# A change to a kernel

A Trainium2 kernel in raw Bass. Each change is traced through the code before it is run; then its result is given, and at the end why.

## The inputs

From the reference program:

~~~python
D_MODEL = 1024
BATCH = 1
SEQ = 512
DEPTH = 1
N_META = 16
EPS = 1e-6
ATT_HEADS = 8
ATT_HEAD_DIM = 64
ATT_WIDTH = ATT_HEADS * ATT_HEAD_DIM
Q_BLOCK = 128
HGRN_HEADS = 8
HGRN_K = 128
HGRN_V = 128
HGRN_KEY_WIDTH = HGRN_HEADS * HGRN_K
HGRN_WIDTH = HGRN_HEADS * HGRN_V
HGRN_CHUNK = 64
N_GROUPS = 4
EXPERTS_PER_GROUP = 8
N_EXPERTS = N_GROUPS * EXPERTS_PER_GROUP
TOP_K = 2
EXPERT_FF = 512
MOE_BLOCK = 128
IN_SIZES = (ATT_WIDTH, ATT_WIDTH, ATT_WIDTH, ATT_HEADS, HGRN_KEY_WIDTH, HGRN_KEY_WIDTH, HGRN_WIDTH, HGRN_WIDTH, D_MODEL, D_MODEL)
IN_WIDTH = sum(IN_SIZES)
D_FF = 2816
FOURIER_GROUPS = 8
FOURIER_GROUP_DIM = 64
D_FOURIER = FOURIER_GROUPS * FOURIER_GROUP_DIM
D_SCONV = 512
SCONV_WIDTH = 3
DN_HEADS = 4
DN_HEAD_DIM = 128
D_DN = DN_HEADS * DN_HEAD_DIM
DN_CONV_WIDTH = 3
CHUNK = 64
N_BRANCH = 3
PROJ_SIZES = (D_FOURIER, 3 * D_SCONV, 3 * D_DN, D_DN, 2 * DN_HEADS, 2 * DN_HEADS, N_BRANCH * D_MODEL)
_drawn_inputs = setup_inputs
def setup_inputs(seed=0):
    out = dict(first_inputs(seed))
    for name, value in second_inputs(seed + 1).items():
        if name != "x":
            out[name + "_2"] = value
    return out
def setup_inputs(seed=0):
    import zlib
    import numpy as np
    out = dict(_drawn_inputs(seed))
    spreads = {}
    factors = {'hgrn_norm_w': 3.416, 'b_router_group': 6.093, 'b_router_expert': 4.662, 'dn_norm_2': 3.91}
    for name, (base, spread) in spreads.items():
        noise = np.random.default_rng([zlib.crc32(name.encode()), seed]).standard_normal(out[name].shape)
        drawn = base * np.exp(spread * noise) if base else spread * noise
        out[name] = jnp.asarray(drawn.astype(out[name].dtype))
    for name, factor in factors.items():
        out[name] = (out[name] * factor).astype(out[name].dtype)
    return out
~~~

## The kernel

This version passes the check below. Parts that the changes do not touch are left out, as marked.

~~~python
from contextlib import ExitStack
import numpy as np
import concourse.bass as bass
from concourse import mybir
F32 = mybir.dt.float32
F32R = mybir.dt.float32r
I32 = mybir.dt.int32
U32 = mybir.dt.uint32
ALU = mybir.AluOpType
ACT = mybir.ActivationFunctionType
AX = mybir.AxisListType.X
MUL, ADD, SUB, MAX = ALU.mult, ALU.add, ALU.subtract, ALU.max
D, NM, S, L = 1024, 16, 512, 528
# ... lines 14 to 34 left out
    at, n = {}, 0
    for name, w in widths.items():
        at[name] = n
# ... lines 38 to 75 left out
    for n, (r0, r1) in enumerate(FOLD):
# ... lines 77 to 85 left out
        self.sem, self.base, self.n, self.engine = sem, base, 0, engine
    def next(self):
        self.n += 1
        return self.sem
# ... lines 90 to 92 left out
    def at(self, n):
        return self.sem, self.base + n
    def last(self):
        return self.sem, self.base + self.n
class Signals:
# ... lines 98 to 121 left out
    def close(self, kept=()):
# ... lines 123 to 125 left out
        self.open = list(kept)
class K:
    def __init__(self, nc, a, out):
        self.nc, self.a, self.out = nc, a, out
        self.P, self.V, self.A, self.G, self.SP = nc.tensor, nc.vector, nc.scalar, nc.gpsimd, nc.sync
        self.sig = Signals(nc)
        self.ps = nc.alloc_psum_tensor("ps", [128, 8, 512], F32).ap()
# ... lines 133 to 147 left out
        self.sq, self.rb = sb("sq", [128, 2, L]), sb("rb", [128, L])
        self.fin, self.eps2 = sb("fing", [128, 2, 8]), sb("eps2", [128, 1])
        self.ones, self.eps, self.warm = sb("o1", [128, 128]), sb("eps", [128, 1]), sb("warm", [128, 1])
# ... lines 151 to 153 left out
    def both(self, name, shape, st=None):
        at = -(-self.nc.sbuf_base // 32) * 32
        x = st.enter_context(self.nc.sbuf_tensor(name, shape, F32)).ap() if st else self.sb(name, shape)
        return x, self.nc.alloc_sbuf_tensor_at(name + "r", shape, F32R, offset=at).ap()
    def at(self, name, shape, offset, dt=F32):
        return self.nc.alloc_sbuf_tensor_at(name, shape, dt, offset=offset).ap()
    def high(self, st, name):
        self.uh = st.enter_context(self.nc.sbuf_tensor(name, [128, 8, L], F32R)).ap()
    def mm(self, out, lhsT, rhs, start, stop):
        return self.P.matmul(out, lhsT, rhs, start=start, stop=stop, skip_group_check=True)
# ... lines 164 to 177 left out
    def give(self, banks, *values):
        for b in banks:
            self.until[b] = values
    def busy(self, b, n):
        self.take(b)
        for _ in range(n):
            self.mm(self.ps[:, b, 0:128], self.ones, self.ones, True, True)
# ... lines 185 to 253 left out
def split(r0, r1):
    return [(r0, r1)] if r1 - r0 <= 512 else [(0, HF), (HF, L)]
# ... lines 256 to 259 left out
def linear(k, b, w, x, r0, r1, first=None):
    for t in range(len(w)):
        if first:
            k.P.wait_ge(*first.at(t + 1))
        for j, (c0, c1) in enumerate(split(r0, r1)):
            ins = k.mm(k.ps[:w[t].shape[-1], b + j, 0:c1 - c0], w[t], x[:, t, c0:c1], t == 0, t == len(w) - 1)
    return ins
def linear3(k, b, w, xh, xl, r0, r1, first=None, at=0):
    wh, wl = w
    n = len(wh)
    for t in range(n):
        if first:
            k.P.wait_ge(*first.at(at + t + 1))
        for p, (w, x) in enumerate(((wh, xh), (wh, xl), (wl, xh))):
            for j, (c0, c1) in enumerate(split(r0, r1)):
                ins = k.mm(k.ps[:, b + j, 0:c1 - c0], w[t], x[t][:, c0:c1],
                           t == 0 and p == 0, t == n - 1 and p == 2)
    return ins
def beside3(k, parts, banks, ws, xh, xl, r0, r1, t):
    ins = []
    k.P.wait_ge(*parts.high.at(t + 1))
    for b, (wh, wl) in zip(banks, ws):
        for p, w in enumerate((wh, wl)):
            for j, (c0, c1) in enumerate(split(r0, r1)):
                k.mm(k.ps[:, b + j, 0:c1 - c0], w[t], xh[t][:, c0:c1], t == 0 and p == 0, False)
    k.P.wait_ge(*parts.low.at(t + 1))
    for b, (wh, wl) in zip(banks, ws):
        for j, (c0, c1) in enumerate(split(r0, r1)):
            i = k.mm(k.ps[:, b + j, 0:c1 - c0], wh[t], xl[t][:, c0:c1], False, t == 7)
        ins.append(i)
    return ins
def first3(k, W, parts, banks, ws, xh, xl, r0, r1):
    cols = list(enumerate(split(r0, r1)))
    k.P.wait_ge(*parts.high.at(1))
    for i, b in enumerate(banks):
        k.P.wait_ge(*W.cast.at(i + 1))
        for j, (c0, c1) in cols:
            k.mm(k.ps[:, b + j, 0:c1 - c0], ws[i][0][0], xh[0][:, c0:c1], True, False)
    k.P.wait_ge(*parts.low.at(1))
    for i, b in enumerate(banks):
        for j, (c0, c1) in cols:
            k.mm(k.ps[:, b + j, 0:c1 - c0], ws[i][0][0], xl[0][:, c0:c1], False, False)
    for i, b in enumerate(banks):
        k.P.wait_ge(*W.rest.at(i + 1))
        for j, (c0, c1) in cols:
            k.mm(k.ps[:, b + j, 0:c1 - c0], ws[i][1][0], xh[0][:, c0:c1], False, False)
def tiles(ap, n):
    return [ap[:, t, :] for t in range(n)]
class Norm:
    def __init__(self, k, r0, gathered=False):
        self.k, self.r0, self.n = k, r0, L - r0
        self.gathered = k.sig.dve("gathered") if gathered else None
        sig = k.sig
        self.square, self.sumsq, self.log, self.root = sig.act("square"), sig.pe("sumsq"), sig.act("log"), sig.act("root")
        self.scaled = sig.dve("scaled")
        self.sigs = [self.square, self.sumsq, self.log, self.root, self.scaled] + ([self.gathered] if gathered else [])
    def table_act(self):
        self.k.table(ACT.Ln)
    def square_act(self, x, m, *values):
        k = self.k
        if m == 0:
            self.table_act()
        after(k.A, *values)
        if m >= 2:
            k.A.wait_ge(*(self.gathered.at(max(m - 2, 1)) if self.gathered else self.sumsq.at(m - 1)))
        k.A.activation(k.sq[:, m % 2, self.r0:L], x[:, m, self.r0:L], ACT.Square).then_inc(self.square.next(), 1)
    def sum_pe(self, m):
# ... lines 327 to 329 left out
        k.P.wait_ge(*self.square.at(m + 1))
        for j, (c0, c1) in enumerate(split(self.r0, L)):
            ins = k.mm(k.ps[:, 6 + j, 0:c1 - c0], k.ones, k.sq[:, m % 2, c0:c1], m == 0, m == 7)
# ... lines 333 to 335 left out
    def gather_dve(self, m):
        k, c = self.k, slice(self.r0, L)
        acc = k.rb[:, 0:self.n]
        k.V.wait_ge(*self.square.at(m + 1))
        if m > 1:
# ... lines 341 to 352 stand in the diff
            k.busy(2 * (k.turn % 3), behind)
    def root_act(self, *values, sums=None):
        k, n = self.k, self.n
        src = k.wide(6) if n > 512 else k.ps[:, 6, 0:n]
        rb = k.rb[:, 0:n]
        k.table(ACT.Ln)
        after(k.A, *values)
        k.A.wait_ge(*(sums or self.sumsq.at(1 if self.gathered else 8)))
# ... lines 361 to 363 left out
        k.A.activation(rb, rb, ACT.Exp, scale=-0.5).then_inc(self.root.next(), 1)
# ... lines 365 to 369 left out
        k.V.scalar_tensor_tensor(out=out[:, m, self.r0:L], in0=x[:, m, self.r0:L], scalar=w[m],
                                 in1=k.rb[:, 0:self.n], op0=MUL, op1=MUL).then_inc(self.scaled.next(), 1)
    def high_act(self, parts, m):
        k, r0 = self.k, self.r0
        parts.high_act(k.uT[:, m, r0:L], k.uh[:, m, r0:L], self.scaled.at(m + 1))
    def low_dve(self, parts, m, *values):
        k, r0 = self.k, self.r0
        parts.low_dve(k.uT[:, m, r0:L], k.uh[:, m, r0:L], k.ul[:, m, r0:L], m, *values)
class Entry:
    def __init__(self, k, r0, gains, y, hi, lo, ahead):
        self.k, self.r0, self.n, self.gains, self.W = k, r0, L - r0, gains, ahead
        self.y, self.hi, self.lo = y, hi, lo
        sig = k.sig
        self.parts = Parts(k, "e")
        self.square, self.log, self.root = sig.act("square"), sig.act("log"), sig.act("root")
        self.gathered, self.sumsq = sig.dve("gathered"), sig.pe("sumsq")
        self.sigs = [self.parts.high, self.parts.low, self.square, self.gathered, self.sumsq, self.log, self.root]
    def high_act(self, m, added):
        k, c = self.k, slice(self.r0, L)
        k.A.wait_ge(*added.at(m + 1))
        k.A.activation(self.hi[:, m, c], k.hT[:, m, c], ACT.Copy, scale=self.gains[m]).then_inc(self.parts.high.next(), 1)
    def low_dve(self, m):
        k, c = self.k, slice(self.r0, L)
        k.V.wait_ge(*self.parts.high.at(m + 1))
        k.V.scalar_tensor_tensor(out=self.lo[:, m, c], in0=k.hT[:, m, c], scalar=self.gains[m],
                                 in1=self.hi[:, m, c].bitcast(F32), op0=MUL, op1=SUB).then_inc(self.parts.low.next(), 1)
    def square_act(self, m):
        k, c = self.k, slice(self.r0, L)
        k.A.activation(self.y[:, m, c], k.hT[:, m, c], ACT.Square).then_inc(self.square.next(), 1)
    def gather_dve(self, m):
        k, y, c = self.k, self.y, slice(self.r0, L)
        k.V.wait_ge(*self.square.at(m + 1))
        if m > 1:
            k.V.wait_ge(*self.gathered.at(m - 1))
        k.V.tensor_tensor(y[:, 0, c], y[:, 0, c], y[:, m, c], ADD).then_inc(self.gathered.next(), 1)
    def between_pe(self, t):
        pass
    def sum_pe(self):
# ... lines 408 to 410 left out
        k.P.wait_ge(*self.gathered.at(7))
        for j, (c0, c1) in enumerate(split(self.r0, L)):
            ins = k.mm(k.ps[:, b + j, 0:c1 - c0], k.ones, self.y[:, 0, c0:c1], True, True)
# ... lines 414 to 417 left out
        rb = k.rb[:, 0:n]
# ... lines 419 to 423 left out
        k.A.activation(rb, rb, ACT.Exp, scale=-0.5).then_inc(self.root.next(), 1)
class Split:
    def __init__(self, k, name):
        self.k, self.place, self.size, self.before = k, [], [], {}
        self.cast, self.rest, self.used = k.sig.act("cast" + name), k.sig.dve("rest" + name), k.sig.pe("used" + name)
# ... lines 429 to 440 left out
    def cast_act(self, i):
        if i < len(self.place):
            self.k.A.wait_ge(*self.k.there(self.place[i]))
            self.k.A.copy(self.halves(i)[0], self.part(i)).then_inc(self.cast.next(), 1)
    def rest_dve(self, i):
        if i < len(self.place):
            self.k.V.wait_ge(*self.cast.at(i + 1))
            high, low = self.halves(i)
            self.k.V.tensor_tensor(low, self.part(i), high.bitcast(F32), SUB).then_inc(self.rest.next(), 1)
    def ahead_act(self, i, d=2):
        j = self.cast.n
        while j <= min(i + d, len(self.place) - 1) and self.place[j] - len(self.k.order) < self.place[i]:
            self.cast_act(j)
            j += 1
        self.before[i] = j
    def ahead_dve(self, i):
        for j in range(self.rest.n, self.before[i]):
            self.rest_dve(j)
# ... lines 459 to 471 left out
        V, h = self.k.V, h.bitcast(F32)
# ... lines 473 to 476 left out
def setup(k):
# ... lines 478 to 488 left out
    k.V.memset(k.ones, 1.0).then_inc(k.set.next(), 1)
    k.V.memset(k.eps, EPS).then_inc(k.set.next(), 1)
    k.join(k.set, k.ld_vec)
class FirstNorm:
    def __init__(self, k):
        self.k, self.n = k, Norm(k, 0)
        self.parts = Parts(k, "u1")
    def act(self, W):
        k = self.k
        for m in range(8):
            self.n.square_act(k.hT, m, k.ld_h[m // 2].last())
        W.cast_act(0)
        W.cast_act(1)
        self.n.root_act()
        for m in range(8):
            self.n.high_act(self.parts, m)
    def pe(self):
        for m in range(8):
            self.n.sum_pe(m)
        self.k.busy(0, 12)
    def dve(self, read, W):
        k = self.k
        W.rest_dve(0)
        W.rest_dve(1)
        for m in range(10):
            if m < 8:
                self.n.scale_dve(k.hT, [k.vec["mix"][:, i:i + 1] for i in range(8)], k.uT, m, k.ld_h[m // 2].last())
            if m >= 2:
                self.n.low_dve(self.parts, m - 2, read.at(m - 1))
class Attention:
    TODO = [(p, j, q) for p in range(4) for j in range(2) for q in range(4)]
    def __init__(self, k, st, norm, parts, oaT):
        self.ahead = None
        self.k, self.norm, self.parts, self.oaT = k, norm, parts, oaT
# ... lines 523 to 526 left out
        self.prob, self.probT = sb("P", [128, 3, L]), sb("PT", [128, 3, 5, 128])
# ... lines 528 to 533 left out
        self.gate_dve, self.ones_set, self.k_out = sig.dve("gate"), sig.dve("ones"), sig.dve("k")
        self.top, self.recip, self.prob_out, self.turn_dve = (sig.dve(n) for n in ("top", "recip", "prob", "turn"))
        self.vd, self.vd_out, self.vturn = k.sq[:, 1, :], sig.act("vd"), sig.pe("vturn")
        self.c_row = [sig.pdma("c0"), sig.pdma("c1")]
        self.sigs = [self.value, self.o_out, self.turn_dve]
        self.W = Split(k, "a")
        k.lend(*k.both("amore", [128, 3, SLOT], st))
        self.bank = {}
# ... lines 542 to 547 left out
    def pe(self):
        k, P = self.k, self.k.P
        P.wait_ge(*k.ld_wf.last())
        self.bank["forget"] = b = k.pair()
        for t in range(8):
            P.wait_ge(*self.norm.scaled.at(t + 1))
            for j, (c0, c1) in enumerate(split(0, L)):
                ins = k.mm(k.ps[0:8, b + j, 0:HF], k.wf[:, t, :], k.uT[:, t, c0:c1], t == 0, t == 7)
# ... lines 556 to 567 left out
    def project_pe(self, p):
        k, W = self.k, self.W
# ... lines 570 to 572 left out
        linear3(k, b, w, uh, ul, NM, L, None if p else self.parts.low).then_inc(W.used.next(), 1)
# ... lines 574 to 583 left out
        P = k.P
# ... lines 585 to 592 left out
        k, P = self.k, self.k.P
# ... lines 594 to 607 left out
        k, P = self.k, self.k.P
# ... lines 609 to 616 left out
        k, P = self.k, self.k.P
# ... lines 618 to 631 left out
        k, A = self.k, self.k.A
# ... lines 633 to 638 left out
        A.activation(f1, f1, ACT.Exp, scale=-1.0).then_inc(g.next(), 1)
        A.wait_ge(*g.last())
        A.activation(f1, f1, ACT.Ln, bias=1.0).then_inc(g.next(), 1)
# ... lines 642 to 665 left out
        k, A, i = self.k, self.k.A, p % 2
        W = self.W
# ... lines 668 to 682 left out
        k, V = self.k, self.k.V
# ... lines 684 to 723 left out
        k, V, i = self.k, self.k.V, p % 2
# ... lines 725 to 744 left out
        self.part, self.chunk, self.bank = {}, {}, {}
    def load(self, W, m):
        k = self.k
        self.W = W
# ... lines 749 to 752 left out
        k, P = self.k, self.k.P
# ... lines 754 to 773 left out
        k, A, i = self.k, self.k.A, self.part[m]
# ... lines 775 to 784 left out
        k, V = self.k, self.k.V
# ... lines 786 to 792 left out
        V.scalar_tensor_tensor(out=k.hT[:, m, NM:L], in0=self.gt[:, m % 2, :], scalar=1.0,
                               in1=k.ps[:, self.bank["prod", m], :], op0=ADD, op1=MUL).then_inc(self.mixed.next(), 1)
# ... lines 795 to 806 left out
class Hgrn:
# ... lines 808 to 832 left out
        self.W, self.part = W, part
        self.bank = {}
# ... lines 835 to 869 left out
        k, W = self.k, self.W
        wh, wl = W.halves_pe(self.part[n, h])
        self.bank[n, h] = b = self.pair()
# ... lines 873 to 899 left out
        k, P, i = self.k, self.k.P, h % 2
# ... lines 901 to 924 left out
    def output_pe(self, h, beat):
        k, P, i, i3 = self.k, self.k.P, h % 2, h % 3
# ... lines 927 to 946 left out
        if beat == 6:
            self.bank["sum", h] = b = self.row()
            P.wait_ge(*self.o_sq.at(h + 1))
            k.mm(k.ps[:, b, :], k.ones, k.sq[:, 0, 0:S], True, True).then_inc(self.sum.next(), 1)
            k.give((b,), self.o_log.at(h + 1))
    def act(self):
        A, lbv = self.k.A, self.lbv
# ... lines 954 to 985 left out
        k, A, i, i3 = self.k, self.k.A, h % 2, h % 3
# ... lines 987 to 1009 left out
        k, A, i3, b = self.k, self.k.A, h % 3, self.bank["vturn", h]
# ... lines 1011 to 1014 left out
        A, i = self.k.A, h % 2
# ... lines 1016 to 1028 left out
        k, A, i = self.k, self.k.A, h % 2
# ... lines 1030 to 1032 left out
    def output_act(self, h, n):
        k, A, i = self.k, self.k.A, h % 2
        if n == 5:
            A.wait_ge(*self.o_out.at(h + 1))
            A.activation(k.sq[:, 0, 0:S], self.oo[:, i, :], ACT.Square).then_inc(self.o_sq.next(), 1)
    def root_act(self, h):
        k, A = self.k, self.k.A
# ... lines 1040 to 1043 left out
        rb = k.rb[:, 0:S]
# ... lines 1045 to 1047 left out
        A.activation(rb, rb, ACT.Exp, scale=-0.5).then_inc(self.root.next(), 1)
    def dve(self):
        k, V = self.k, self.k.V
# ... lines 1051 to 1080 left out
        k, V, W, i = self.k, self.k.V, self.W, h % 2
# ... lines 1082 to 1107 left out
        k, V, i = self.k, self.k.V, h % 2
# ... lines 1109 to 1159 left out
        k, V, i, i3 = self.k, self.k.V, h % 2, h % 3
# ... lines 1161 to 1181 left out
class MixOut:
    def __init__(self, k, st, oh, oh_at, gt, nrm, W):
        self.k, self.oh, self.oh_at, self.gt, self.nrm, self.W = k, oh, oh_at, gt, nrm, W
# ... lines 1185 to 1193 left out
        self.bank = {}
# ... lines 1195 to 1197 left out
        self.bank[i] = b = k.pair()
        linear3(k, b, w, tiles(xh, 8), tiles(xl, 8), r0, r0 + S, first).then_inc(self.W.used.next(), 1)
        k.give((b, b + 1), free)
    def pe(self):
# ... lines 1202 to 1215 left out
        k.P.wait_ge(*self.nrm.gathered.at(7))
# ... lines 1217 to 1231 left out
        k, A, W = self.k, self.k.A, self.W
# ... lines 1233 to 1257 left out
        k, V, W = self.k, self.k.V, self.W
# ... lines 1259 to 1353 left out
class Route:
    def __init__(self, k, st, mix, nxt):
        self.k, self.mix, self.norm, self.nxt = k, mix, mix.nrm, nxt
# ... lines 1357 to 1379 left out
        self.biased, self.gdiff, self.vdiff, self.both = (sig.dve(n) for n in ("biased", "gdiff", "vdiff", "both"))
# ... lines 1381 to 1386 left out
        self.bank = {}
    def pe(self):
        k, P = self.k, self.k.P
# ... lines 1390 to 1407 left out
        ins = k.mm(k.ps[:, b + 1, 0:32], k.ones, self.pre[:, 3, :], True, True)
# ... lines 1409 to 1434 left out
        A, ps, b = self.k.A, self.k.ps, self.bank["row", i]
# ... lines 1436 to 1439 left out
    def act(self):
        k, A = self.k, self.k.A
        norm, mix = self.norm, self.mix
        A.wait_ge(*mix.logits.at(8))
        A.wait_ge(*norm.gathered.at(6))
# ... lines 1445 to 1450 left out
        A.activation(self.rt, self.rt, ACT.Exp, scale=-0.5).then_inc(self.rooted.next(), 1)
# ... lines 1452 to 1471 left out
    def first_dve(self, out, eq, w):
        V, s, m = self.k.V, self.step, self.s[:, 3, 0:4]
# ... lines 1474 to 1478 left out
        V.tensor_tensor(out, eq, m.unsqueeze(2).to_broadcast(list(eq.shape)), ALU.is_equal).then_inc(s.next(), 1)
    def dve(self):
        k, V, mix, iota = self.k, self.k.V, self.mix, self.k.con["io"]
# ... lines 1482 to 1489 left out
        k, V, s = self.k, self.k.V, self.step
# ... lines 1491 to 1525 left out
        V.scalar_tensor_tensor(out=ee, in0=oh[:, 0], scalar=-BIG, in1=ee, op0=MUL, op1=ADD).then_inc(s.next(), 1)
# ... lines 1527 to 1549 left out
        k, V, s = self.k, self.k.V, self.step
# ... lines 1551 to 1555 left out
    def place_dve(self):
        k, V, s = self.k, self.k.V, self.step
# ... lines 1558 to 1576 left out
        V.tensor_tensor_scan(end, k.ones[:, 0:32], nob, 0.0, MUL, ADD).then_inc(s.next(), 1)
# ... lines 1578 to 1585 left out
        V.scalar_tensor_tensor(out=f(6), in0=f(9), scalar=-64.0, in1=f(6), op0=MUL, op1=ADD).then_inc(s.next(), 1)
# ... lines 1587 to 1593 left out
        V.scalar_tensor_tensor(out=f(11), in0=f(11), scalar=NE - 1.0, in1=f(7), op0=ADD, op1=SUB).then_inc(s.next(), 1)
        V.wait_ge(*s.last())
        V.scalar_tensor_tensor(out=f(10), in0=f(9), scalar=1.0, in1=f(11), op0=ALU.min, op1=MUL).then_inc(s.next(), 1)
# ... lines 1597 to 1624 left out
class Experts:
    def __init__(self, k, st, route, more, free, nxt, ahead):
        self.nxt, self.ahead = nxt, ahead
# ... lines 1628 to 1630 left out
        both = k.both("rmore", [128, more, SLOT], st)
        used = k.at("rused", [128, 1, SLOT], 100032), k.at("rusedr", [128, 1, SLOT], 100032, F32R)
# ... lines 1633 to 1646 left out
        self.x_out, self.silu, self.y_act, self.high = sig.act("exout"), sig.act("silu"), sig.act("ey"), sig.act("eyhigh")
        self.prod, self.h_out, self.y_dve, self.low = sig.dve("eprod"), sig.dve("ehout"), sig.dve("ey"), sig.dve("eylow")
        self.ones, self.added, self.split = sig.dve("eones"), sig.dve("eadded"), sig.dve("esplit")
# ... lines 1650 to 1698 left out
    def to_pe(self, n):
        k, b, (q, m) = self.k, self.bank("to", n), divmod(n, 8)
        k.take(b)
        if m == 0:
            k.P.wait_ge(*self.low.at(q + 2 if q == NE // 2 - 1 else q + 1))
            k.P.wait_ge(*self.ones.at(q + 1))
# ... lines 1705 to 1740 left out
    def act(self):
        k, A = self.k, self.k.A
        self.rows_act(0)
        for e in range(NE + 1):
# ... lines 1745 to 1757 left out
            if e:
# ... lines 1759 to 1764 left out
                if e > NE - 2:
                    A.wait_ge(*self.y_act.at(e))
                    A.copy(self.yh[q % 2][p:p + 64, 0:512], self.yb[q % 2][p:p + 64, 0:512]).then_inc(self.high.next(), 1)
                elif p:
                    A.wait_ge(*self.y_dve.at(e))
                    A.wait_ge(*self.y_act.at(e))
# ... lines 1771 to 1774 left out
        k, A = self.k, self.k.A
# ... lines 1776 to 1814 left out
    def first_rest_dve(self):
        k, V = self.k, self.k.V
        y, yh, yl = (x[1][0:64] for x in (self.yb, self.yh, self.yl))
        V.wait_ge(*self.y_dve.at(NE - 1))
        V.tensor_copy(yh[:, 512:1024], y[:, 512:1024]).then_inc(self.split.next(), 1)
        V.wait_ge(*self.split.last())
        V.wait_ge(*self.high.at(NE // 2))
        V.tensor_tensor(yl, y, yh.bitcast(F32), SUB).then_inc(self.low.next(), 1)
    def second_rest_dve(self):
# ... lines 1824 to 1827 left out
        V.tensor_copy(yh[:, 512:1024], out).then_inc(self.split.next(), 1)
        V.wait_ge(*self.split.last())
        V.tensor_tensor(yl[:, 512:1024], out, yh[:, 512:1024].bitcast(F32), SUB).then_inc(self.y_dve.next(), 1)
# ... lines 1831 to 1960 left out
class BlockEnd:
    def __init__(self, k):
# ... lines 1963 to 1973 left out
        self.sigs = [self.small, self.gathered, self.scale_h, self.mhigh, self.mlow, self.msum, self.mlog, self.mroot,
                     self.square, self.sumsq, self.log, self.root, self.mean, self.rlog, self.rroot, self.rsum,
                     self.parts.high, self.parts.low, k.ld_m2]
# ... lines 1977 to 1983 left out
    def meta_dve(self):
        k, V, x = self.k, self.k.V, self.k.hT[:, :, 0:NM]
        y = k.sq[:, 0, 0:8 * NM].rearrange("p (a c) -> p a c", a=8)
        V.wait_ge(*k.ld_m2.at(16))
        V.tensor_tensor(y, x, x, MUL).then_inc(self.small.next(), 1)
    def meta_pe(self):
# ... lines 1990 to 1992 left out
        for m in range(8):
            ins = k.mm(k.ps[:, 7, 0:NM], k.ones, k.sq[:, 0, NM * m:NM * m + NM], m == 0, m == 7)
# ... lines 1995 to 2003 left out
    def act(self, added, W):
# ... lines 2005 to 2007 left out
        for m in range(8):
            A.wait_ge(*added.at(4 * NE - 7 + m))
            A.activation(k.uh[:, m, NM:L], k.hT[:, m, NM:L], ACT.Copy, scale=k.fin[:, 1, m:m + 1]).then_inc(
                self.parts.high.next(), 1)
            if m == 3:
                k.table(ACT.Ln)
                W.cast_act(3)
            if m >= 3:
                self.square_act(m - 3)
        for m in range(5, 8):
            self.square_act(m)
    def square_act(self, m):
        k = self.k
        k.A.activation(self.squares[:, m, :], k.hT[:, m, NM:L], ACT.Square).then_inc(self.square.next(), 1)
    def dve(self, exp, W):
# ... lines 2023 to 2031 left out
        for i in range(3):
            W.rest_dve(i)
        add(2)
        for m in range(1, 8):
# ... lines 2036 to 2038 left out
            if m >= 3:
                self.gather_dve(m - 3)
            if m == 5:
                W.rest_dve(3)
        for m in range(5, 8):
            self.gather_dve(m)
    def gather_dve(self, m):
        k, V = self.k, self.k.V
        sq, w = self.squares[:, m, :], k.fin[:, 0, m:m + 1]
        V.wait_ge(*self.square.at(m + 1))
        if m:
            V.wait_ge(*self.gathered.at(m))
            V.scalar_tensor_tensor(out=self.acc, in0=sq, scalar=w, in1=self.acc, op0=MUL, op1=ADD).then_inc(
                self.gathered.next(), 1)
        else:
            V.tensor_scalar(self.acc, sq, w, None, MUL).then_inc(self.gathered.next(), 1)
    def low_dve(self, m):
        k = self.k
        k.V.wait_ge(*self.parts.high.at(m + 1))
        k.V.scalar_tensor_tensor(out=self.lo[:, m, NM:L], in0=k.hT[:, m, NM:L], scalar=k.fin[:, 1, m:m + 1],
                                 in1=k.uh[:, m, NM:L].bitcast(F32), op0=MUL, op1=SUB).then_inc(self.parts.low.next(), 1)
    def pe(self, exp):
        self.exp = exp
        self.k.busy(0, 8)
# ... lines 2063 to 2069 left out
    def sum_pe(self):
        k = self.k
        k.take(6)
        k.P.wait_ge(*self.gathered.at(8))
        k.mm(k.ps[:, 6, :], k.ones, self.acc, True, True).then_inc(self.sumsq.next(), 1)
# ... lines 2075 to 2087 left out
    def mean_pe(self):
# ... lines 2089 to 2091 left out
        k.mm(k.ps[:, b, :], k.ones, self.squares[:, 0, :], True, True).then_inc(self.mean.next(), 1)
        k.give((b, b + 1), self.rlog.at(1))
    def late_act(self):
        k, r = self.k, self.k.sq[:, 0, 0:S]
# ... lines 2096 to 2100 left out
    def late_dve(self, m):
        k, h = self.k, self.k.hT[:, m, NM:L]
        k.V.wait_ge(*self.rroot.at(1))
        k.V.scalar_tensor_tensor(out=h, in0=h, scalar=k.vec["fin"][:, m:m + 1], in1=k.sq[:, 0, 0:S], op0=MUL,
# ... lines 2105 to 2140 left out
class Ffn:
    NT = [8, 8, 6]
    def __init__(self, k, st, name, r0, norm, W, w_fi, w_fo, g1, nxt, free):
# ... lines 2144 to 2152 left out
        self.post = Norm(k, r0, True)
# ... lines 2154 to 2158 left out
        self.sigs = [self.added] if nxt is None else [self.added, nxt.parts.low, nxt.gathered, nxt.square]
# ... lines 2160 to 2183 left out
    def give(self, b, value):
        self.k.give((b, b + 1) if self.r0 == 0 else (b,), value)
    def first_pe(self):
# ... lines 2187 to 2192 left out
        for t in range(8):
            norm.between_pe(t)
            if t == 0:
                ws = [self.W.columns(i) for i in range(3)]
                first3(k, self.W, norm.parts, banks, ws, uh, ul, self.r0, L)
            else:
                ins = beside3(k, norm.parts, banks, ws, uh, ul, self.r0, L, t)
# ... lines 2200 to 2223 left out
    def pe(self):
# ... lines 2225 to 2228 left out
        for g in range(3):
# ... lines 2230 to 2244 left out
            for m in range(4 if g == 2 and not self.nxt else 8):
# ... lines 2246 to 2248 left out
                hs = [(8 * g + x) % 10 for x in range(nt)]
                linear3(k, b, w, [self.hh[:, x, :] for x in hs], [self.hl[:, x, :] for x in hs],
                        r0, L, None if m else self.ph.low, 8 * g).then_inc(self.W.used.next(), 1)
                k.give((b, b + 1), self.y.at(8 * g + m + 1))
# ... lines 2253 to 2259 stand in the diff
        k, r0, W, nxt = self.k, self.r0, self.W, self.nxt
        for i in range(4, 7):
            W.cast_act(i)
        self.norm.root_act()
        for g in range(3):
# ... lines 2265 to 2272 left out
            for m in range(8):
                W.ahead_act(self.out(g, m))
                if g == 0 and m == 4 and r0 == 0:
                    self.norm.late_act()
                if g == 2 and m and (nxt or m <= 4):
# ... lines 2278 to 2289 stand in the diff
                nxt.high_act(m, self.added)
                nxt.square_act(m)
                if m == 5:
                    nxt.W.cast_act(3)
    def dve(self):
        k, r0, V, W, y, nxt = self.k, self.r0, self.k.V, self.W, self.k.uT, self.nxt
        rb = self.row(k.rb[:, 0:L - r0])
        for g in range(3):
# ... lines 2298 to 2311 left out
                V.tensor_tensor(self.row(s), self.row(s), rb, MUL).then_inc(self.prod.next(), 1)
                self.ph.low_dve(s, self.hh[:, n % 10, r0:L], self.hl[:, n % 10, r0:L], n)
                if g == 1 and r0 == 0:
                    self.norm.late_dve(j)
            for m in range(8):
# ... lines 2317 to 2323 stand in the diff
                dst, src = self.row(y[:, m, r0:L]), self.acc(self.bank[i])
                if g == 0:
                    V.tensor_copy(dst, src).then_inc(self.y.next(), 1)
                else:
                    V.wait_ge(*self.y.at(8 * g - 7 + m))
                    V.tensor_tensor(dst, src, dst, ADD).then_inc(self.y.next(), 1)
                    if g == 2 and m >= 2:
                        self.post.gather_dve(m - 1)
# ... lines 2332 to 2341 stand in the diff
            if nxt and m:
                nxt.low_dve(m - 1)
        if nxt:
            nxt.low_dve(7)
            nxt.W.rest_dve(3)
            for m in range(1, 8):
                nxt.gather_dve(m)
    def add_dve(self, m):
        k, V, r0 = self.k, self.k.V, self.r0
        h = k.hT[:, m, r0:L]
        V.wait_ge(*self.post.scaled.at(m + 1))
        V.scalar_tensor_tensor(out=h, in0=k.uT[:, m, r0:L], scalar=0.5, in1=h, op0=MUL, op1=ADD).then_inc(
            self.added.next(), 1)
class Tail:
    POOLED = ((0, 1, 2, 3, 4, 5, 6), (4, 5, 6, 7))
    SENT = (((0, 2), (2, 4), (4, 6), (6, 8)), ((4, 6), (6, 8), (0, 2), (2, 4)))
    def __init__(self, f, st):
        self.f, self.k, self.post = f, f.k, f.post
        k, sig = f.k, f.k.sig
        self.first, self.root = sig.pe("tfirst"), sig.act("troot")
        self.square, self.gathered, self.sumsq, self.log = sig.act("tsquare"), sig.dve("tgathered"), sig.pe("tsumsq"), \
# ... lines 2363 to 2373 left out
    def y_at(self, x, m):
        return self.f.y.at(17 + m + 4 * x if m >= 4 else 17 + m)
# ... lines 2376 to 2381 left out
    def product_pe(self, x, m):
# ... lines 2383 to 2392 left out
        k.give((b,), self.y_at(x, m))
    def pe(self):
# ... lines 2395 to 2402 left out
        k.P.wait_ge(*self.gathered.at(4))
        k.mm(k.ps[:, 6, 0:256], k.ones, acc[:, self.half(0)], True, True).then_inc(self.sumsq.next(), 1)
# ... lines 2405 to 2407 left out
        k.P.wait_ge(*self.gathered.at(7))
        k.mm(k.ps[:, 7, 0:256], k.ones, acc[:, self.half(1)], True, False)
        k.P.wait_ge(*self.square.at(8))
        k.mm(k.ps[:, 7, 0:256], k.ones, k.sq[:, 1, self.cols(1)], False, True).then_inc(self.sumsq.next(), 1)
    def square_act(self, x, m):
        k, c = self.k, self.cols(x)
        k.A.wait_ge(*self.y_at(x, m))
        k.A.wait_ge(*(self.gathered.at(4 * x + m - 5) if m >= 6 else self.post.gathered.at(m - 2)))
        k.A.activation(k.sq[:, m % 2, c], k.uT[:, m, c], ACT.Square).then_inc(self.square.next(), 1)
# ... lines 2417 to 2422 left out
    def act(self):
        self.k.table(ACT.Ln)
        for x in range(2):
            for m in range(4, 8):
                self.square_act(x, m)
            self.root_act(x)
    def y_dve(self, x, m):
# ... lines 2430 to 2433 left out
    def gather_dve(self, x, m):
        k, V, acc = self.k, self.k.V, self.k.rb[:, self.half(x)]
        V.wait_ge(*self.square.at(4 * x + m - 3))
        V.wait_ge(*(self.gathered.at(4 * x + m - 4) if m > 4 else self.post.gathered.at(3)))
        V.tensor_tensor(acc, k.sq[:, m % 2, self.cols(x)], acc, ADD).then_inc(self.gathered.next(), 1)
    def scale_dve(self, x, m):
        k, V, y = self.k, self.k.V, self.k.uT[:, m, self.cols(x)]
        V.wait_ge(*self.root.at(x + 1))
        V.wait_ge(*self.y_at(x, m))
# ... lines 2443 to 2449 left out
    def dve(self):
        k, V = self.k, self.k.V
        self.post.gather_dve(3)
        V.tensor_scalar(self.gain, gain_all(k, self.f.g1), 0.5, None, MUL).then_inc(self.halved.next(), 1)
        for m in range(4, 8):
            self.y_dve(0, m)
            if m > 4:
                self.gather_dve(0, m - 1)
        self.gather_dve(0, 7)
        self.y_dve(1, 4)
        self.y_dve(1, 5)
        self.gather_dve(1, 4)
        self.scale_dve(0, 0)
        self.scale_dve(0, 1)
        self.y_dve(1, 6)
        self.gather_dve(1, 5)
        self.scale_dve(0, 2)
        self.scale_dve(0, 3)
        self.y_dve(1, 7)
        self.gather_dve(1, 6)
# ... lines 2470 to 2516 left out
class Decays:
    def __init__(self, k, st):
        self.k = k
        sb = lambda name, shape: st.enter_context(k.nc.sbuf_tensor(name, shape, F32)).ap()
        self.bl = k.sq[0:16, 1, :]
# ... lines 2522 to 2578 left out
    def pe2(self):
# ... lines 2580 to 2586 left out
        k.mm(k.ps[0:C2, b, 96:144], k.ones[0:C2, 0:C2], g, True, True).then_inc(self.cums.next(), 1)
# ... lines 2588 to 2928 left out
class DeltaNet:
# ... lines 2930 to 3004 left out
    def at(self, x, d, n):
        return x[:, d, C2 * n:C2 * n + C2]
# ... lines 3007 to 3062 left out
    def norm_pe(self, h, x):
        k = self.k
        self.bank["norm", h, x] = b = self.beside()
        k.P.wait_ge(*self.square.at(2 * h + x + 1))
# ... lines 3067 to 3071 left out
    def prepare_pe(self, h, fill):
        k, P = self.k, self.k.P
        for y, n in enumerate("vk"):
            x = self.source(n, h)
            P.wait_ge(*(self.unit.at(2 * h + 1) if y else self.silu.at(3 * h + 3)))
            for g in range(2):
                self.bank["turn", h, y, g] = b = self.one()
                for c in range(3):
                    c0 = C2 * (3 * g + c)
# ... lines 3081 to 3198 left out
    def finish_pe(self, h, fill):
# ... lines 3200 to 3203 left out
        k.mm(k.ps[:, b, :], k.ones, k.sq[:, 0, 0:S], True, True).then_inc(self.osum.next(), 1)
# ... lines 3205 to 3253 left out
    def square_act(self, n, h, x):
        self.k.A.wait_ge(*self.silu.last())
        self.k.A.activation(self.xb[:, x, 1:L + 1], self.source(n, h), ACT.Square).then_inc(self.square.next(), 1)
# ... lines 3257 to 3363 left out
    def finish_act(self, h, fill):
        k, A = self.k, self.k.A
        A.wait_ge(*self.of_add.at(6 * h + 6))
        A.activation(k.sq[:, 0, 0:S], self.of[:, NM:L], ACT.Square).then_inc(self.osq.next(), 1)
# ... lines 3368 to 3375 left out
    def dve(self):
# ... lines 3377 to 3381 left out
        for h in range(4):
# ... lines 3383 to 3387 left out
            for d in range(2):
                V.tensor_tensor(self.k.sq[:, d, :], self.source("q", h), self.EG[:, d, :], MUL).then_inc(
# ... lines 3390 to 3394 left out
            if h == 3:
                self.heads.W.rest_dve(0)
                self.heads.W.rest_dve(1)
# ... lines 3398 to 3589 left out
class MixerEnd:
    def __init__(self, k, st, heads, gates, net, gains, nxt):
# ... lines 3592 to 3594 left out
        self.g_back, self.h_back = sig.pdma("gback"), sig.pdma("hback")
        self.gated, self.merged = sig.dve("dgated"), sig.dve("merged")
        self.y_act, self.y_dve, self.scaled, self.added = sig.act("my"), sig.dve("my"), sig.dve("mscaled"), sig.dve("madd")
        self.W = Split(k, "m2")
        self.pm, self.post = Parts(k, "mg"), Norm(k, NM, True)
# ... lines 3600 to 3606 stand in the diff
            for x in range(2):
                self.W.load(k.a["w_o2"][c, :, 1024 * x:1024 * x + 1024])
    def first_pool(self, net):
        G = self.k.G
# ... lines 3611 to 3616 left out
    def pe(self):
# ... lines 3618 to 3633 left out
            k.give((b,), self.gated.at(m + 1))
        k.turn = 2
        for m in range(8):
            w = self.W.halves_pe(m)
            self.bank["o", m] = b = k.pair()
# ... lines 3639 to 3645 stand in the diff
            self.pm.high_act(k.hT[:, m, NM:L], k.uh[:, m, NM:L], self.merged.at(m + 1), scale=0.5)
            if m in (2, 4):
# ... lines 3648 to 3662 stand in the diff
            self.nxt.square_act(m)
            if m == 5:
                self.nxt.W.cast_act(3)
    def dve(self):
        k, V, W, y = self.k, self.k.V, self.W, self.gb
        for m in range(10):
# ... lines 3669 to 3677 left out
            if m in (1, 3):
                self.heads.W.rest_dve(m // 2 + 2)
            if m == 6:
                W.rest_dve(0)
            if m >= 2:
                n = m - 2
                self.pm.low_dve(k.hT[:, n, NM:L], k.uh[:, n, NM:L], k.ul[:, n, NM:L], n, scale=0.5)
        W.rest_dve(1)
        for m in range(8):
# ... lines 3687 to 3701 stand in the diff
            if m:
                self.nxt.low_dve(m - 1)
        self.nxt.low_dve(7)
        self.nxt.W.rest_dve(3)
        for m in range(1, 8):
            self.nxt.gather_dve(m)
    def add_dve(self, m):
        k, V = self.k, self.k.V
        V.wait_ge(*self.post.scaled.at(m + 1))
# ... lines 3711 to 3763 left out
def side(*parts):
    a = np.concatenate(parts, axis=2)
# ... lines 3766 to 3862 left out
~~~

## The check

Each version is built for the chip and then run in the instruction-level simulator with its race detector on. The run must end, and the outputs must be finite and agree with the reference within bounds. A version can fail by a data race, a semaphore race, a deadlock, NaN or inf, wrong values, a read of memory that it has not written, or a refusal by the build. The simulator fills memory that was never written with NaN and refuses most reads of bytes that still belong to an earlier tile.

## Change 1, to the kernel above

~~~diff
--- before.py
+++ after.py
@@ -341,12 +341,15 @@
             k.V.wait_ge(*self.gathered.at(m - 1))
         k.V.tensor_tensor(acc, k.sq[:, m % 2, c], k.sq[:, 0, c] if m == 1 else acc, ADD).then_inc(self.gathered.next(), 1)
     def gathered_pe(self, before=0, behind=0):
-        k = self.k
+        k, parts = self.k, list(enumerate(split(0, self.n)))
         k.take(6, 7)
-        k.busy(6, before)
-        k.P.wait_ge(*self.gathered.at(7))
-        for j, (c0, c1) in enumerate(split(0, self.n)):
-            ins = k.mm(k.ps[:, 6 + j, 0:c1 - c0], k.ones, k.rb[:, c0:c1], True, True)
+        k.P.wait_ge(*self.gathered.at(6))
+        for j, (c0, c1) in parts:
+            k.mm(k.ps[:, 6 + j, 0:c1 - c0], k.ones, k.rb[:, c0:c1], True, False)
+        k.busy(0, before)
+        k.P.wait_ge(*self.square.at(8))
+        for j, (c0, c1) in parts:
+            ins = k.mm(k.ps[:, 6 + j, 0:c1 - c0], k.ones, k.sq[:, 1, self.r0 + c0:self.r0 + c1], False, True)
         ins.then_inc(self.sumsq.next(), 1)
         k.give((6, 7), self.log.at(1))
         if behind:
@@ -2253,7 +2256,7 @@
                 if g == 0 and m == 2 and r0 == 0:
                     self.norm.mean_pe()
         if self.nxt:
-            self.post.gathered_pe(8, 14)
+            self.post.gathered_pe(0, 20)
         else:
             self.tail.pe()
     def act(self):
@@ -2278,12 +2281,12 @@
                     self.post.square_act(k.uT, m - 1, self.y.at(16 + m))
                     if nxt and m >= 6:
                         nxt.W.cast_act(m - 6)
+                    if nxt and m == 7:
+                        nxt.W.cast_act(2)
         if nxt is None:
             self.tail.act()
             return
         self.post.square_act(k.uT, 7, self.y.at(24))
-        if nxt:
-            nxt.W.cast_act(2)
         self.post.root_act()
         if nxt:
             for m in range(8):
@@ -2317,7 +2320,8 @@
                 i = self.out(g, m)
                 W.ahead_dve(i)
                 if nxt and g == 2 and m == 7:
-                    nxt.W.rest_dve(0)
+                    for x in range(3):
+                        nxt.W.rest_dve(x)
                 if not nxt and g == 2 and m >= 4:
                     continue
                 V.wait_ge(*W.used.at(i + 1))
@@ -2332,10 +2336,6 @@
         if nxt is None:
             self.tail.dve()
             return
-        self.post.gather_dve(7)
-        if nxt:
-            nxt.W.rest_dve(1)
-            nxt.W.rest_dve(2)
         for m in range(8):
             self.post.scale_dve(y, self.gain1, y, m, self.y.at(17 + m))
             self.add_dve(m)
@@ -3600,7 +3600,7 @@
         self.sigs = [self.added, nxt.parts.low, nxt.gathered, nxt.square]
         self.bank = {}
     def y_at(self, m):
-        return (self.y_act if m % 2 else self.y_dve).at(m // 2 + 1)
+        return self.y_dve.at(5) if m == 7 else (self.y_act if m % 2 else self.y_dve).at(m // 2 + 1)
     def sp(self):
         k = self.k
         for c in range(4):
@@ -3639,7 +3639,7 @@
             linear3(k, b, w, tiles(k.uh, 8), tiles(k.ul, 8), NM, L,
                     None if m else self.pm.low).then_inc(self.W.used.next(), 1)
             k.give((b, b + 1), self.y_at(m))
-        self.post.gathered_pe(13, 14)
+        self.post.gathered_pe(0, 22)
     def act(self):
         k, A, W, y = self.k, self.k.A, self.W, self.gb
         for m in range(8):
@@ -3648,15 +3648,17 @@
                 W.cast_act(m // 2 - 1)
         for m in range(8):
             W.ahead_act(m)
-            if m % 2:
+            if m % 2 and m < 7:
                 A.wait_ge(*W.used.at(m + 1))
                 A.copy(y[:, m, NM:L], k.ps[:, self.bank["o", m], :]).then_inc(self.y_act.next(), 1)
             if m:
                 self.post.square_act(y, m - 1, self.y_at(m - 1))
             if m >= 6:
                 self.nxt.W.cast_act(m - 6)
-        self.post.square_act(y, 7, self.y_at(7))
         self.nxt.W.cast_act(2)
+        A.wait_ge(*W.used.at(8))
+        A.wait_ge(*self.post.gathered.at(5))
+        A.activation(k.sq[:, 1, NM:L], k.ps[:, self.bank["o", 7], :], ACT.Square).then_inc(self.post.square.next(), 1)
         self.post.root_act()
         for m in range(8):
             self.nxt.high_act(m, self.added)
@@ -3687,15 +3689,15 @@
             W.ahead_dve(m)
             if m == 7:
                 self.nxt.W.rest_dve(0)
-            if m % 2 == 0:
-                V.wait_ge(*W.used.at(m + 1))
+                self.post.gather_dve(5)
+                self.post.gather_dve(6)
+                self.nxt.W.rest_dve(1)
+                self.nxt.W.rest_dve(2)
+            if m % 2 == 0 or m == 7:
+                V.wait_ge(*(W.used.at(m + 1) if m < 7 else self.post.square.at(8)))
                 V.tensor_copy(y[:, m, NM:L], k.ps[:, self.bank["o", m], :]).then_inc(self.y_dve.next(), 1)
-            if m >= 3:
+            if 3 <= m < 7:
                 self.post.gather_dve(m - 2)
-        self.post.gather_dve(6)
-        self.post.gather_dve(7)
-        self.nxt.W.rest_dve(1)
-        self.nxt.W.rest_dve(2)
         for m in range(8):
             self.post.scale_dve(y, self.gains, y, m, self.y_at(m))
             self.add_dve(m)
~~~

### Trace

1. Hunks in order.
 - `gathered_pe`: PE waits `gathered.at(6)`, opens groups in banks 6/7 from `k.rb`, calls `k.busy(0, before)`, waits `square.at(8)`, closes the groups from `k.sq[:, 1, ...]`.
 - `Ffn.pe`: the call becomes `(0, 20)`.
 - `Ffn.act`: `nxt.W.cast_act(2)` moves to trip m=7, ahead of the last square.
 - `Ffn.dve`: three `rest_dve` at m=7; `gather_dve(7)` and the later rests go.
 - `MixerEnd.y_at`: 7 maps to `y_dve.at(5)`.
 - `MixerEnd.pe`: the call becomes `(0, 22)`.
 - `MixerEnd.act`: no copy of y 7; the eighth square reads PSUM; cast 2 precedes it.
 - `MixerEnd.dve`: gather 6 plus rests 1 and 2 move to m=7, with gather 5 now ahead of the copy; DVE copies y 7 after `square.at(8)`; gather 7 goes.

2. Is the sum still all eight squares? Gather 1 adds `sq[:,1]` and `sq[:,0]` into `rb`; gathers 2 to 6 add one each. Count 6 therefore means squares 0..6. Square 7 goes to `sq[:, 7 % 2]`, slot 1, at columns `r0:L`. The new read is `self.r0 + c0:self.r0 + c1`: with r0=16, n=512, it is 16:528; with r0=0 it is the halves of 0:528. `rb` is read as `c0:c1`, as `acc = k.rb[:, 0:self.n]` was written. The eight terms are complete and the columns align.

3. PSUM flags. The first matmul in bank 6 (and 7 for r0=0) has start True, stop False; the second has start False on the same columns. The Trainium skill's PSUM page says a matmul without `first_mm` adds where the bit is set, and the first matmul set it. Does something clear it in between? `busy(0, 0)` issues no matmul, and its bank would be 0. Each bank holds one group, so the accumulation stands.

4. Does `busy(0, 0)` hang in its `take(0)`? The body of `take` is left out, but `give` stores values in `until`. In MixerEnd `k.turn = 2`, so if pairs come as 2*(turn%3), trips 0..7 use banks 4,0,2,4,0,2,4,0: bank 0 holds product 7 and is given `y_at(7)`, `y_dve.at(5)`. DVE makes that count after `post.square.at(8)`, which ACT makes after `W.used.at(8)` and `gathered.at(5)`. PE issued `W.used` 8 before `gathered_pe`. None of those waits for sumsq, so no cycle. In Ffn the values are `y` counts that DVE makes before root. This costs time only.

5. Is the `sq[:,1]` slot safe? `square_act` at m=7 waits `gathered.at(max(m - 2, 1))` = 5, and gather 5 read square 5 from slot 1. The hand-written square has `A.wait_ge(*self.post.gathered.at(5))`, the same count. PE's read is ordered by `square.at(8)`. Later overwrites: `root_act` waits `self.sumsq.at(1)`, which rides on the last matmul; matmuls complete in program order per the Trainium skill's TensorE page, so the earlier `rb` reads are also done before `Exp` rewrites `rb`.

6. Ffn run by hand for nxt.
 - DVE: `if g == 2 and m >= 2` gives gather 1 at m=2, gather 4 at m=5, gather 6 at m=7: six counts.
 - ACT at m=6: square 5 (y 22, gathered 3), cast 0. At m=7: square 6 (y 23, gathered 4), casts 1 and 2. Then square 7 (y 24, gathered 5).
 - DVE at m=7: `ahead_dve`, then rests 0..2 needing cast 3. ACT reaches that cast needing only y 23 and gathered 4, both emitted by DVE at m=6 or earlier. Then y 24, then gather 6 on square 6, already issued.
 No cycle between ACT and DVE.

7. Can cast 2 wait for a load that waits for product 7? `cast_act` waits `k.there(self.place[i])`. The loading lines are left out. If the slot is freed by product 7's `used`, PE needs its cast and rest, which `ahead_act` and `ahead_dve` supply before the new waits, and a pair whose earlier holder was product 4, already evacuated. PE can finish with ACT and DVE standing there. Is the half's storage private and short? `first3` consumes three columns at once and `W.cast_act(i)` for 4..6 runs before the root, so depth exceeds three; the printed protection is the same wait for casts 0 and 1.

8. MixerEnd by hand.
 - `y_dve`: m=0,2,4,6 give 1..4, m=7 gives 5; `y_act`: m=1,3,5 give 1..3. `y_at(5)` is `y_act.at(3)`.
 - Gathers: m=3..6 give 1..4, then 5 and 6 at m=7.
 - ACT m=6 square 5 needs gathered 3; m=7 square 6 needs y_dve 4 and gathered 4, both made at DVE m=6. DVE gather 5 needs square 6 count, gather 6 needs square 7 count: both are issued before ACT's final waits. Rests need casts 2 and 3, before `W.used.at(8)` on ACT.
 - ACT's eighth square makes post.square count 8; DVE then copies.
 The chain runs to the end.

9. Do ACT and DVE collide on product 7's bank? ACT reads it after `W.used.at(8)`; DVE reads it after `self.post.square.at(8)`, the completion of ACT's read. Bank release is `y_dve.at(5)`, later than both. Shapes: 512 fp32 columns in, `NM:L` = 512 out; ScalarE may read PSUM.

10. Waits removed. `gather_dve(7)` carried DVE's wait on square 8 and gathered 6; in Ffn DVE next goes to `scale_dve`, whose lines are partly left out, reading `k.rb` after root in the passing order. Root follows sumsq, which follows square 8. ACT's y 7 copy took `W.used.at(8)`; it reappears before the PSUM square. Does any printed line still need post `gathered.at(7)`? Tail uses `post.gathered.at(3)` and its own signal; MixOut waits on its own `nrm.gathered` in its own code. No leftover waiter appears.

11. Behind-filler: `busy(2 * (k.turn % 3), 20)` takes the bank first; only the count grew, and the banks are not 6/7, so the logs are not disturbed.

12. Weighing: counts, slots, flags and orders all close. The riskiest access is the pair of ACT and DVE reads of product 7's bank, closed by `self.post.square.at(8)`; the remaining uncertainty is the earlier cast 2 against left-out load lines. The forecast is a pass.

Verdict before the run: it passes the check (chance of passing: 87 in 100).

### Result

The version passed the check.

## Why change 1 passed

A near version failed with a data race:

~~~text
PsumBankConflict: PSUM bank conflict (core 0): Activation READ(ps) and the earlier DVE READ(ps) both use PSUM bank 0, partitions 0-31, and nothing orders them: the earlier instruction is DVE instruction #2052 and engine Activation is only synchronized with DVE instructions through #2048.
Prior Instruction I-22307 : DVE TensorCopy wait:S[pe_vturn35]>=29 out=[dt.float32@mgb_21685_set+3712:[[4224, 128], [1, 512]]] in=[dt.float32@ps_set:[[4096, 128], [1, 512]]]  update:S[dve_prob32]++1
[cut]
~~~

From that version to this one:

~~~diff
--- before.py
+++ after.py
@@ -3639,5 +3639,5 @@
             linear3(k, b, w, tiles(k.uh, 8), tiles(k.ul, 8), NM, L,
                     None if m else self.pm.low).then_inc(self.W.used.next(), 1)
-            k.give((b, b + 1), self.y_at(m), *([self.post.square.at(8)] if m == 7 else []))
+            k.give((b, b + 1), self.y_at(m))
         self.post.gathered_pe(0, 22)
     def act(self):
@@ -3695,5 +3695,5 @@
                 self.nxt.W.rest_dve(2)
             if m % 2 == 0 or m == 7:
-                V.wait_ge(*W.used.at(m + 1))
+                V.wait_ge(*(W.used.at(m + 1) if m < 7 else self.post.square.at(8)))
                 V.tensor_copy(y[:, m, NM:L], k.ps[:, self.bank["o", m], :]).then_inc(self.y_dve.next(), 1)
             if 3 <= m < 7:
~~~

The riskiest place is product 7's PSUM bank in MixerEnd. The change lets ACT square `k.ps[:, self.bank["o", 7], :]` directly while DVE still copies the same bank into `y`. In the passing version DVE waits `self.post.square.at(8)` when m is 7. That count is raised by ACT's PSUM square, so DVE reads only after ACT's read has completed.

The near version gave DVE `W.used.at(m + 1)`, the same event ACT awaits, so nothing ordered the two readers. Its message names the DVE TensorCopy on bank 0. The destination offset 3712 equals 7 × 528 + 16, which is `y[:, 7, NM:L]`, and, if pairs come as `2 * (k.turn % 3)` (the body of `pair` is left out), the rotation from `k.turn = 2` also puts product 7 in bank 0. The Activation READ is likely the PSUM square, since the printed message does not name that instruction.

The deciding rule is in the message and on the PSUM skill page alike: two engines, even two readers, may not use one bank and quadrant unordered.

The shorter `k.give((b, b + 1), self.y_at(m))` also holds, because `y_dve.at(5)` now follows the square and so covers both readers. The sum stays complete: gathered 6 covers squares 0 to 6, and the second matmul adds slot 1. Neither version's run on a chip was made (not run).

The trace in hindsight. The forecast was right. Step 9 decided it: it named ACT's and DVE's reads of product 7's bank and closed them with DVE's wait on `self.post.square.at(8)`, the very wait that the near version's copy lacks. Step 4's bank rotation, 4,0,2,4,0,2,4,0, agrees with bank 0 in the message.



Step 7, on the earlier cast 2, rested on left-out load lines, and step 4 on the unseen body of `take`. Step 10 rested partly on left-out scale lines. The pass settles that none of these deadlocked or raced in the simulator.

To carry over. When a change makes a second engine read the same PSUM bank and quadrant directly, check that one reader is ordered after the other's completion, not only after the matmul both follow, and that the bank's release follows both reads.
